# A change to a kernel

A Trainium2 kernel in raw Bass. Each change is traced through the code before it is run; then its result is given, and at the end why.

## The inputs

From the reference program:

~~~python
D_MODEL = 1024
BATCH = 1
SEQ = 512
DEPTH = 1
MEM_LEN = 256
BLOCK_Q = 128
SB_HEADS = 8
SB_HEAD_DIM = 64
DF_HEADS = 4
DF_HEAD_DIM = 64
MX_HEADS = 4
MX_HEAD_DIM = 128
SB_WIDTH = SB_HEADS * SB_HEAD_DIM
DF_WIDTH = DF_HEADS * 2 * DF_HEAD_DIM
MX_WIDTH = MX_HEADS * MX_HEAD_DIM
IN_WIDTH = 3 * SB_WIDTH + 3 * DF_WIDTH + MX_WIDTH
N_BRANCH = 3
ROPE_THETA = 500000.0
ROPE_DIM = DF_HEAD_DIM // 4
PEER_HEADS = 8
PEER_NKEYS = 128
PEER_EXPERTS = PEER_NKEYS * PEER_NKEYS
PEER_TOPK = 16
PEER_QDIM = 256
PEER_HALF = PEER_QDIM // 2
PEER_CHUNK = 128
LN_EPS = 1e-5
RMS_EPS = 1e-5
DEEPNORM_ALPHA = (2.0 * DEPTH) ** 0.25
DEEPNORM_BETA = (8.0 * DEPTH) ** -0.25
kernel_name = "hybrid_sb_diff_mem_peer_block"
_drawn_inputs = setup_inputs
def setup_inputs(seed: int = 0) -> dict:
    key = jax.random.key(seed)
    ks = jax.random.split(key, 24)
    f32 = jnp.float32
    nrm = lambda k, shape, s: jax.random.normal(k, shape, f32) * s
    D = D_MODEL
    x = nrm(ks[0], (BATCH, SEQ, D), 1.0)
    mem = nrm(ks[1], (BATCH, MEM_LEN, D), 1.0)
    offset = jax.random.randint(ks[2], (BATCH, 1), 0, 1024, dtype=jnp.int32)
    positions = offset + jnp.arange(SEQ, dtype=jnp.int32)[None, :]
    return {
        "x": x,
        "mem": mem,
        "positions": positions,
        "w_in": nrm(ks[3], (DEPTH, D, IN_WIDTH), D ** -0.5),
        "w_mem_kv": nrm(ks[4], (DEPTH, D, 2 * MX_WIDTH), D ** -0.5),
        "df_lambda": nrm(ks[5], (DEPTH, 4, DF_HEAD_DIM), 0.1),
        "df_norm_g": 1.0 + nrm(ks[6], (DEPTH, 2 * DF_HEAD_DIM), 0.02),
        "w_gate": nrm(ks[7], (DEPTH, D, N_BRANCH * D), D ** -0.5),
        "b_gate": nrm(ks[8], (DEPTH, N_BRANCH * D), 0.02),
        "w_br_sb": nrm(ks[9], (DEPTH, SB_WIDTH, D), SB_WIDTH ** -0.5),
        "w_br_df": nrm(ks[10], (DEPTH, DF_WIDTH, D), DF_WIDTH ** -0.5),
        "w_br_mx": nrm(ks[11], (DEPTH, MX_WIDTH, D), MX_WIDTH ** -0.5),
        "w_out": nrm(ks[12], (DEPTH, D, D), DEEPNORM_BETA * D ** -0.5),
        "ln1_g": 1.0 + nrm(ks[13], (DEPTH, D), 0.02),
        "ln1_b": nrm(ks[14], (DEPTH, D), 0.02),
        "w_query": nrm(ks[15], (DEPTH, D, PEER_HEADS * PEER_QDIM), D ** -0.5),
        "sub_keys": nrm(ks[16], (DEPTH, PEER_HEADS, 2, PEER_NKEYS, PEER_HALF), PEER_HALF ** -0.5),
        "u_tab": nrm(ks[17], (DEPTH, PEER_EXPERTS, D), D ** -0.5),
        "v_tab": nrm(ks[18], (DEPTH, PEER_EXPERTS, D), DEEPNORM_BETA),
        "ln2_g": 1.0 + nrm(ks[19], (DEPTH, D), 0.02),
        "ln2_b": nrm(ks[20], (DEPTH, D), 0.02),
    }
def setup_inputs(seed=0):
    import zlib
    import numpy as np
    out = dict(_drawn_inputs(seed))
    spreads = {}
    factors = {'df_norm_g': 3.083, 'b_gate': 4.426, 'ln2_g': 2.837, 'ln2_b': 2.949}
    for name, (base, spread) in spreads.items():
        noise = np.random.default_rng([zlib.crc32(name.encode()), seed]).standard_normal(out[name].shape)
        drawn = base * np.exp(spread * noise) if base else spread * noise
        out[name] = __import__('jax').numpy.asarray(drawn.astype(out[name].dtype))
    for name, factor in factors.items():
        out[name] = (out[name] * factor).astype(out[name].dtype)
    return out
~~~

## The kernel

This version passes the check below. Parts that the changes do not touch are left out, as marked.

~~~python
from contextlib import ExitStack
# ... lines 2 to 7 stand in the diff
ALU = mybir.AluOpType
ACT = mybir.ActivationFunctionType
AX_X = mybir.AxisListType.X
P = 128
T = 512
NT = T // P
D = 1024
KD = D // P
M = 256
NM = M // P
HD = 64
ROUNDS = 4
SEGS = 9
SBQ, SBK, SBV, DFQ, DFK, DFV, MXQ, MXK, MXV = range(SEGS)
UNITS = [SBQ, SBK, SBV, DFQ, DFK, "swap_q", "swap_k", DFV, MXQ, MXK, MXV]
NU = len(UNITS)
NB = 3
FT = D // P
# ... lines 26 to 31 stand in the diff
LN_EPS = 1e-5
RMS_EPS = 1e-5
ALPHA = 2.0 ** 0.25
# ... lines 35 to 38 left out
REGION_B = 15104
# ... lines 40 to 45 left out
NEG_BIG = -3.0e38
WIDTH = [T - P * kb for kb in range(NT)]
OFF = [sum(WIDTH[:kb]) for kb in range(NT)]
CAUSAL = sum(WIDTH)
C_IDENT, C_TRI, C_ONES, C_PERM = 0, P, 2 * P, 3 * P
# ... lines 51 to 56 left out
class Steps:
    def __init__(self):
        self.base, self.k = 0, 0
    def add(self):
# ... lines 61 to 64 left out
    def enter(self, i, per):
        self.start, self.per = self.base + self.k, per
        self.base, self.k = i * per + self.start, 0
# ... lines 68 to 70 left out
def build_layer(nc, xT_d, x_d, memT_d, pos_d, w_mix_d, lam_d, df_g_d, w_gate_d, b_gate_d, w_br_d,
                w_out_d, ln_d, w_query_d, keysT_d, uv_d, const_d, masks_d, out_d):
    ctx = ExitStack()
    with ctx:
        def sb(name, shape, dt=F32):
# ... lines 76 to 88 stand in the diff
        rope_r = region_a[:, at + 3 * T:at + 4 * T]
# ... lines 90 to 103 stand in the diff
        sb_aT = [part(CAUSAL) for _ in range(2)]
        soft_e = [part(T) for _ in range(2)]
        soft_l = [part(T) for _ in range(2)]
        df_p = [[part(T) for _ in range(2)] for _ in range(2)]
        df_pT = part(T)
        mx_pT = part(M)
        df_sq, df_on = part(T), part(T)
# ... lines 111 to 142 stand in the diff
        df_g = sb("df_g", [P, 1])
        df_g8 = sb("df_g8", [P, 1])
        lam_in = sb("lam_in", [P, 4, HD])
# ... lines 146 to 179 left out
        ident = const[:, C_IDENT:C_IDENT + P]
# ... lines 181 to 187 left out
        rope_sign = const[:, C_SIGN:C_SIGN + 1]
        bank = [ctx.enter_context(nc.psum_tensor(f"bank{b}", [P, 512], F32)) for b in range(8)]
        PROJ, SOFT, SCORE = bank[0:2], bank[2:4], bank[4:6]
# ... lines 191 to 203 stand in the diff
        negmax_ready, probs_ready = sem("negmax_ready"), sem("probs_ready")
        turned, turned_copied = sem("turned"), sem("turned_copied")
        sb_out_done, sb_out_copied = sem("sb_out_done"), sem("sb_out_copied")
        df_out_done, rms_ready, normed_ready = sem("df_out_done"), sem("rms_ready"), sem("normed_ready")
        mx_out_done, mx_out_used = sem("mx_out_done"), sem("mx_out_used")
# ... lines 209 to 224 stand in the diff
        negbest_ready, bestexp_ready, chosen_ready = sem("negbest_ready"), sem("bestexp_ready"), sem("chosen_ready")
        row_loaded = [sem(f"row_loaded{r}") for r in range(RING)]
        row_used = sem("row_used")
# ... lines 228 to 282 stand in the diff
                sp.dma_start(out_d[:, t, :], acc[:, t, :]).then_inc(out_stored, 16)
# ... lines 284 to 304 stand in the diff
                pe.wait_ge(unit_used, i * NU + (u + 2 if u == 0 else u + 1))
                if seg in ("swap_q", "swap_k"):
                    raw = UNITS.index(DFQ if seg == "swap_q" else DFK)
                    pe.wait_ge(unit_used, i * NU + raw + 1 + 2)
# ... lines 309 to 333 stand in the diff
                pe.matmul(out[:, 0:WIDTH[kb]], sb_kT[r, kb * P:(kb + 1) * P], sb_qT[r, kb * P:T],
                          start=True, stop=False)
                return pe.matmul(out[:, 0:P], masks[:, 0, :], masks[:, 1, :], start=False, stop=stop)
            def z_block(i, a, kb):
                n = a * NT + kb
                if n == 0:
                    pe.wait_ge(unit_used, i * NU + 2 + 2)
# ... lines 341 to 343 left out
            def stick_block(i, a, kb):
# ... lines 345 to 349 left out
                mm = pe.matmul(out[:, 0:WIDTH[kb]], neg_tri, softplus[a][:, OFF[kb]:OFF[kb] + WIDTH[kb]],
                               start=False, stop=(kb == NT - 1))
                for later in range(kb + 1, NT):
                    mm = pe.matmul(out[:, (later - kb) * P:WIDTH[kb]], neg_ones,
# ... lines 354 to 380 left out
            def turn_and_sum(i, t):
                pe.wait_ge(probs_ready, i * 2 * NT + 2 * t + 1)
                for kb in range(t + 1):
                    mm = pe.transpose(TURN[0][:, kb * P:(kb + 1) * P], df_p[t % 2][0][:, kb * P:(kb + 1) * P], ident)
                mm.then_inc(turned, 1)
                pe.wait_ge(probs_ready, i * 2 * NT + 2 * t + 2)
                for kb in range(NM):
                    mm = pe.transpose(TURN[1][:, kb * P:(kb + 1) * P], mx_p[t % 2][:, kb * P:(kb + 1) * P], ident)
# ... lines 389 to 392 left out
                for kb in range(t + 1):
                    mm = pe.matmul(SUM[:, t * P:(t + 1) * P], df_pT[:, kb * P:(kb + 1) * P],
                                   df_v[:, kb * P:(kb + 1) * P], start=(kb == 0), stop=(kb == t))
                mm.then_inc(df_out_done, 1)
                pe.wait_ge(turned_copied, i * (2 * NT + 1) + 2 * t + 2)
                for kb in range(NM):
                    mm = pe.matmul(MXOUT[:, t * P:(t + 1) * P], mem_v[:, kb * P:(kb + 1) * P],
                                   mx_pT[:, kb * P:(kb + 1) * P], start=(kb == 0), stop=(kb == NM - 1))
# ... lines 401 to 407 stand in the diff
                project(i, 2)
                z_block(i, 0, 0)
                z_block(i, 0, 1)
# ... lines 411 to 439 left out
                for t in range(NT):
                    mm = pe.transpose(TURN[0][:, t * P:(t + 1) * P], df_on[:, t * P:(t + 1) * P], ident)
                mm.then_inc(turned, 1)
# ... lines 443 to 452 stand in the diff
                    for k in range(ROUNDS):
# ... lines 454 to 484 stand in the diff
                if half == 0:
                    pe.wait_ge(keys_loaded, h * 16 + 16)
                    pe.wait_ge(query_copied, h * 2 + 2)
                    if head > 0:
                        pe.wait_ge(keyscore_copied, h * 2)
                for t in (2 * half, 2 * half + 1):
                    for u in range(2):
                        c = (t % 2) * 2 * NK + u * NK
                        mm = pe.matmul(KEYSCORE[half][:, c:c + NK], peer_qT[:, u, t * P:(t + 1) * P], keysT[:, u, :],
                                       start=True, stop=True)
                mm.then_inc(keyscore_done, 1)
            def sum_rows(h, t, e):
# ... lines 497 to 499 left out
                for n in range(2):
                    mm = pe.matmul(VSUM[t % 2][n][:, :], diag[:, e % RING, :],
                                   rows[:, e % RING, D + n * 512:D + (n + 1) * 512],
                                   start=(e == 0), stop=(e == TOPK - 1))
                mm.then_inc(row_used, 1)
            def experts(h, ahead):
# ... lines 506 to 518 stand in the diff
            with pe.Fori(0, HEADS - 1) as h:
                experts(h, True)
            experts(HEADS - 1, False)
        @block.scalar
        def _(act):
            steps = Steps()
            act.wait_ge(const_loaded, 16 * CONST_LOADS)
# ... lines 526 to 557 left out
            with act.Fori(0, ROUNDS) as i:
# ... lines 559 to 569 left out
                for t in range(NT):
                    ins = act.activation(df_sq[:, t * P:(t + 1) * P], SUM[:, t * P:(t + 1) * P], ACT.Square,
# ... lines 572 to 579 left out
            with act.Fori(0, FT) as f:
                for b in range(NB):
                    act.wait_ge(gate_done, f * NB + b + 1)
                    act.wait_ge(branch_used, f * NB + b + 1)
                    act.activation(gate[:, b, :], GATE[b][:, :], ACT.Sigmoid,
                                   bias=b_gate[:, b, bass.ds(f, 1)]).then_inc(gate_ready, 1)
            def rough_rstd(n):
                act.wait_ge(var_ready, n + 1)
                t = n % NT
                act.activation(ln_l[:, t:t + 1], ln_v[:, t:t + 1], ACT.Ln).then_inc(act_step, steps.add())
                act.wait_ge(act_step, steps.value())
                act.activation(ln_r[:, t:t + 1], ln_l[:, t:t + 1], ACT.Exp, scale=-0.5).then_inc(rstd_ready, 1)
# ... lines 592 to 601 stand in the diff
                    copy_x1T(t - 1)
            copy_x1T(NT - 1)
            def copy_queries(h, u):
                act.wait_ge(query_done, h * 2 + u + 1)
                act.activation(peer_qT[:, u, :], QUERY[u][:, :], ACT.Copy).then_inc(query_copied, 1)
            def copy_keyscores(h, half):
                act.wait_ge(keyscore_done, h * 2 + half + 1)
                act.activation(score[:, 2 * half:2 * half + 2],
                               KEYSCORE[half][:, :].rearrange("p (t u n) -> p t u n", t=2, u=2),
                               ACT.Copy).then_inc(keyscore_copied, 1)
# ... lines 612 to 650 left out
        def _(dve):
            steps = Steps()
            def then(ins):
                ins.then_inc(dve_step, steps.add())
                dve.wait_ge(dve_step, steps.value())
            dve.sem_inc(unit_used, 2)
# ... lines 657 to 662 stand in the diff
            for j in range(2):
                k, r = (rope_cos, rope_r) if j == 0 else (rope_cos, rope_k)
                then(dve.tensor_scalar(k, angle, 1.0 / TWO_PI, 0.25 * j, ALU.mult, ALU.add))
                then(dve.tensor_scalar(k, k, ROUND_MAGIC, None, ALU.add))
                then(dve.tensor_scalar(k, k, -ROUND_MAGIC, None, ALU.add))
                then(dve.scalar_tensor_tensor(r, k, -PI_A, angle, ALU.mult, ALU.add))
                then(dve.scalar_tensor_tensor(r, k, -PI_B, r, ALU.mult, ALU.add))
                then(dve.scalar_tensor_tensor(r, k, -PI_C, r, ALU.mult, ALU.add))
# ... lines 671 to 676 stand in the diff
            dve.wait_ge(sines_ready, 2)
            then(dve.tensor_scalar(rope_sin, rope_sin, rope_sign, None, ALU.mult))
# ... lines 679 to 681 left out
            def unit(i, u):
                seg, src = UNITS[u], PROJ[u % 2]
                dve.wait_ge(unit_done, i * NU + u + 1)
                if seg in (SBQ, DFQ):
                    dst = sb_qT if seg == SBQ else df_raw[0]
                    dve.tensor_scalar(dst, src[:, :], QSCALE, None, ALU.mult).then_inc(unit_used, 1)
                elif seg == MXQ:
                    dve.tensor_scalar(mx_qT, src[:, :], MXSCALE, None, ALU.mult).then_inc(unit_used, 1)
                elif seg in ("swap_q", "swap_k"):
                    raw = df_raw[seg == "swap_k"]
# ... lines 692 to 728 left out
            with dve.Fori(0, ROUNDS) as i:
# ... lines 730 to 760 left out
                dve.tensor_tensor(df_on.rearrange("p (t d) -> p t d", t=NT),
                                  SUM[:, :].rearrange("p (t d) -> p t d", t=NT),
                                  df_rms[:, :].unsqueeze(2).to_broadcast([P, NT, P]), ALU.mult).then_inc(normed_ready, 1)
                dve.wait_ge(turned, (i + 1) * (2 * NT + 1))
                dve.tensor_scalar(o_branch[:, 1, bass.ds(i, 1), :], TURN[0][:, :].rearrange("p (o t) -> p o t", o=1),
                                  df_g8[:, :], None, ALU.mult).then_inc(turned_copied, 1)
                dve.wait_ge(mx_out_done, i + 1)
                dve.tensor_copy(o_branch[:, 2, bass.ds(i, 1), :], MXOUT[:, :].rearrange("p (o t) -> p o t", o=1)
                                ).then_inc(mx_out_used, 1)
# ... lines 770 to 776 stand in the diff
                    dve.tensor_tensor(part_sum[:, b, :], gate[:, b, :], BRANCH[b][:, :],
                                      ALU.mult).then_inc(branch_used, 1)
# ... lines 779 to 786 stand in the diff
                for n in range(2):
                    ins = dve.bn_stats(stats[:, t, n, :], src[:, n * 512:(n + 1) * 512])
                then(ins)
                then(dve.bn_aggr(mean_var[:, t, :], stats[:, t, :, :].rearrange("p n c -> p (n c)")))
                dve.tensor_scalar(ln_v[:, t:t + 1], mean_var[:, t, 1:2], LN_EPS, None, ALU.add).then_inc(var_ready, 1)
            def normalise(src, t, n, gb):
                dve.wait_ge(rstd_ready, n + 1)
                r, v = ln_r[:, t:t + 1], ln_v[:, t:t + 1]
                then(dve.tensor_scalar(ln_t[:, t:t + 1], r, r, v, ALU.mult, ALU.mult))
                then(dve.tensor_scalar(ln_t[:, t:t + 1], ln_t[:, t:t + 1], -0.5, 1.5, ALU.mult, ALU.add))
                then(dve.tensor_tensor(ln_u[:, t:t + 1], ln_t[:, t:t + 1], r, ALU.mult))
# ... lines 798 to 818 stand in the diff
                def chosen_then(ins):
                    ins.then_inc(choose_step, chain.add())
                    dve.wait_ge(choose_step, chain.value())
                dve.wait_ge(keyscore_copied, h * 2 + t // 2 + 1)
                dve.sem_inc(choices_begun, 1)
                first, rest = slice(0, 8), slice(8, TOPK)
                s = score[:, t]
                for u in range(2):
                    ins = dve.max(top_v[:, u, first], s[:, u, :])
                chosen_then(ins)
                for u in range(2):
                    dve.max_index(top_i[:, u, first], top_v[:, u, first], s[:, u, :])
                    ins = dve.match_replace(score_cut[:, u, :], top_v[:, u, first], s[:, u, :], NEG_BIG)
                chosen_then(ins)
                for u in range(2):
                    ins = dve.max(top_v[:, u, rest], score_cut[:, u, :])
                chosen_then(ins)
                for u in range(2):
                    ins = dve.max_index(top_i[:, u, rest], top_v[:, u, rest], score_cut[:, u, :])
                ins = dve.tensor_tensor(cand.rearrange("p (i j) -> p i j", i=TOPK),
# ... lines 839 to 871 left out
            def experts(h, ahead):
                for t in range(NT):
# ... lines 874 to 885 left out
                    for n in range(2):
                        c = slice(n * 512, (n + 1) * 512)
                        ins = dve.tensor_tensor(acc[:, t, c], acc[:, t, c], VSUM[t % 2][n][:, :], ALU.add)
# ... lines 889 to 896 left out
            dve.wait_ge(ln2_loaded, 32)
            for t in range(NT):
                dve.wait_ge(vsum_used, (HEADS - 1) * NT + t + 1 + 2)
                variance(acc[:, t, :], t)
                normalise(acc[:, t, :], t, NT + t, ln2_gb).then_inc(out_ready, 1)
def kernel(**inputs):
    import ml_dtypes
    import numpy as np
    import concourse.bacc as bacc
# ... lines 906 to 912 stand in the diff
    w_br = np.stack([a["w_br_sb"][0], a["w_br_df"][0], a["w_br_mx"][0]])
    w_br = w_br.reshape(NB, ROUNDS, P, FT, P).transpose(3, 0, 2, 1, 4)
    arrays = {
        "xT": a["x"][0].T,
# ... lines 917 to 929 stand in the diff
        "uv": np.concatenate([a["u_tab"][0], a["v_tab"][0]], axis=1),
    }
    row, col = np.arange(P)[:, None], np.arange(P)[None, :]
    rope, half = HD // 4, HD // 8
# ... lines 934 to 959 left out
~~~

## The check

Each version is built for the chip and then run in the instruction-level simulator with its race detector on. The run must end, and the outputs must be finite and agree with the reference within bounds. A version can fail by a data race, a semaphore race, a deadlock, NaN or inf, wrong values, a read of memory that it has not written, or a refusal by the build. The simulator fills memory that was never written with NaN and refuses most reads of bytes that still belong to an earlier tile.

## Change 1, to the kernel above

~~~diff
--- before.py
+++ after.py
@@ -2,6 +2,7 @@
 import concourse.bass as bass
 from concourse import mybir
 F32 = mybir.dt.float32
+F32R = mybir.dt.float32r
 BF16 = mybir.dt.bfloat16
 U32 = mybir.dt.uint32
 I32 = mybir.dt.int32
@@ -26,6 +27,8 @@
 HEADS = 8
 NK = 128
 TOPK = 16
+WRING = 3
+WBLOCKS = ROUNDS * SEGS
 RING = 8
 GROUP = 2
 LAMBDA_INIT = 0.8 - 0.6
@@ -76,13 +79,17 @@
             return ctx.enter_context(nc.sbuf_tensor(name, shape, dt))
         def sem(name):
             return ctx.enter_context(nc.semaphore(name))
-        region_a = sb("region_a", [P, RING * 2 * D])
-        w_seg = [region_a[:, s * D:(s + 1) * D].rearrange("p (k c) -> p k c", k=KD) for s in range(SEGS)]
-        w_out = region_a[:, 0:KD * D].rearrange("p (k n) -> p k n", k=KD)
+        region_a_at = (nc.sbuf_base + 63) // 64 * 64
+        region_b_at = region_a_at + 4 * RING * 2 * D
+        sb("slab", [P, RING * 2 * D + REGION_B + 16])
+        def at_offset(name, shape, dt, offset):
+            return nc.alloc_sbuf_tensor_at(name, shape, dt, offset=offset)
+        region_a = at_offset("region_a", [P, RING * 2 * D], F32, region_a_at)
         rows = region_a[:, :].rearrange("p (r c) -> p r c", r=RING)
-        at = SEGS * D
-        memT = region_a[:, at:at + KD * M].rearrange("p (k m) -> p k m", k=KD)
-        at += KD * M
+        w_raw = region_a[:, 0:WRING * D].rearrange("p (j c) -> p j c", j=WRING)
+        w_hi = at_offset("w_hi", [P, WRING, D], F32R, region_a_at + 4 * WRING * D)
+        w_lo = at_offset("w_lo", [P, WRING, D], F32R, region_a_at + 8 * WRING * D)
+        at = 3 * WRING * D
         rope_cos = region_a[:, at:at + T]
         rope_sin = region_a[:, at + T:at + 2 * T]
         rope_k = region_a[:, at + 2 * T:at + 3 * T]
@@ -90,14 +97,18 @@
         at += 4 * T
         df_raw = [region_a[:, at + j * T:at + (j + 1) * T] for j in range(2)]
         at += 2 * T
-        assert at <= RING * 2 * D
-        region_b = sb("region_b", [P, REGION_B])
+        x_nat = region_a[:, at:at + NT * D].rearrange("p (t d) -> p t d", t=NT)
+        assert at + NT * D <= RING * 2 * D
+        region_b = at_offset("region_b", [P, REGION_B], F32, region_b_at)
         at = 0
         def part(n):
             nonlocal at
             at += n
             assert at <= REGION_B
             return region_b[:, at - n:at]
+        xT_raw = part(KD * T).rearrange("p (k t) -> p k t", k=KD)
+        memT_raw = part(KD * M).rearrange("p (k m) -> p k m", k=KD)
+        at = 0
         sb_qT, sb_kT, sb_v, df_v, mx_qT = part(T), part(T), part(T), part(T), part(T)
         mem_kT, mem_v = part(M), part(M)
         softplus = [part(CAUSAL) for _ in range(2)]
@@ -111,32 +122,35 @@
         mx_p = [part(M) for _ in range(2)]
         swapped = part(T)
         pos_i = swapped.bitcast(I32)
-        at = 0
-        x_nat = part(NT * D).rearrange("p (t d) -> p t d", t=NT)
+        mergedT_hi = at_offset("mergedT_hi", [P, FT, T], F32R, region_b_at)
+        mergedT_lo = at_offset("mergedT_lo", [P, FT, T], F32R, region_b_at + 4 * FT * T)
+        at = 2 * FT * T
         ln1_gb = part(2 * D).rearrange("p (j d) -> p j d", j=2)
+        gate = part(NB * T).rearrange("p (b t) -> p b t", b=NB)
+        part_sum = part(NB * T).rearrange("p (b t) -> p b t", b=NB)
+        w_br = part(NB * ROUNDS * P).rearrange("p (b k c) -> p b k c", b=NB, k=ROUNDS)
         at = 0
         acc = part(NT * D).rearrange("p (t d) -> p t d", t=NT)
-        ln2_gb = part(2 * D).rearrange("p (j d) -> p j d", j=2)
         w_q = part(2 * D).rearrange("p (u k c) -> p u k c", u=2, k=KD)
         keysT = part(2 * NK).rearrange("p (u n) -> p u n", u=2)
         peer_qT = part(2 * T).rearrange("p (u t) -> p u t", u=2)
-        score = part(NT * 2 * NK).rearrange("p (t u n) -> p t u n", t=NT, u=2)
         score_cut = part(2 * NK).rearrange("p (u n) -> p u n", u=2)
         cand, cand_cut = part(TOPK * TOPK), part(TOPK * TOPK)
+        assert at <= 2 * FT * T
+        at = 2 * FT * T
+        ln2_gb = part(2 * D).rearrange("p (j d) -> p j d", j=2)
+        score = part(NT * 2 * NK).rearrange("p (t u n) -> p t u n", t=NT, u=2)
         onehot = part(2 * TOPK * TOPK).rearrange("p (u e i) -> p u e i", u=2, e=TOPK)
         diag = part(RING * P).rearrange("p (e c) -> p e c", e=RING)
-        at = 0
-        part(NT * D + 2 * D)
-        gate = part(NB * T).rearrange("p (b t) -> p b t", b=NB)
-        part_sum = part(NB * T).rearrange("p (b t) -> p b t", b=NB)
-        xT = sb("xT", [P, KD, T])
+        xT_hi = sb("xT_hi", [P, KD, T], F32R)
+        xT_lo = sb("xT_lo", [P, KD, T], F32R)
+        memT_hi = sb("memT_hi", [P, KD * M], F32R)
+        memT_lo = sb("memT_lo", [P, KD * M], F32R)
+        memTs = [m[:, :].rearrange("p (k m) -> p k m", k=KD) for m in (memT_hi, memT_lo)]
+        wqs = [m[:, :].rearrange("p (u k c) -> p u k c", u=2, k=KD) for m in (memT_hi, memT_lo)]
         oT = sb("oT", [P, NB * ROUNDS * T])
         o_branch = oT[:, :].rearrange("p (b i t) -> p b i t", b=NB, i=ROUNDS)
-        x1T = oT[:, 0:KD * T].rearrange("p (k t) -> p k t", k=KD)
-        x1 = xT[:, :, :].rearrange("p k t -> p (k t)").rearrange("p (t d) -> p t d", t=NT)
-        mergedT = sb("mergedT", [P, FT, T])
-        w_gate = sb("w_gate", [P, NB, KD, P])
-        w_br = sb("w_br", [P, NB, ROUNDS, P])
+        x1 = oT[:, 0:NT * D].rearrange("p (t d) -> p t d", t=NT)
         b_gate = sb("b_gate", [P, NB, FT])
         const = sb("const", [P, NCONST])
         masks = sb("masks", [P, 3, P], BF16)
@@ -191,13 +205,17 @@
         TURN = [bank[6], bank[3]]
         SUM, MXOUT = bank[7], bank[2]
         GATE, BRANCH = [bank[0], bank[1], bank[4]], [bank[5], bank[2], bank[3]]
-        MIX = [[bank[0], bank[1]], [bank[4], bank[5]]]
-        XTURN = [bank[2], bank[3]]
+        MIX = [[bank[0], bank[1]], [bank[4], bank[5]], [bank[2], bank[3]], [bank[6], bank[7]]]
         VSUM = [[bank[0], bank[1]], [bank[4], bank[5]]]
         QUERY = [bank[2], bank[3]]
         KEYSCORE = [bank[6], bank[7]]
-        const_loaded, xT_loaded, memT_loaded = sem("const_loaded"), sem("xT_loaded"), sem("memT_loaded")
-        w_loaded = [sem(f"w_loaded{s}") for s in range(SEGS)]
+        const_loaded, memT_loaded = sem("const_loaded"), sem("memT_loaded")
+        xT_loaded = [sem(f"xT_loaded{k}") for k in range(KD)]
+        w_loaded = [sem(f"w_loaded{j}") for j in range(WRING)]
+        w_rounded, w_split = sem("w_rounded"), sem("w_split")
+        wq_rounded, wq_split = sem("wq_rounded"), sem("wq_split")
+        xT_rounded, xT_split, memT_rounded, memT_split = (sem("xT_rounded"), sem("xT_split"),
+                                                          sem("memT_rounded"), sem("memT_split"))
         unit_done, unit_used = sem("unit_done"), sem("unit_used")
         z_ready, softlog_ready, softplus_ready = sem("z_ready"), sem("softlog_ready"), sem("softplus_ready")
         score_ready, score_used = sem("score_ready"), sem("score_used")
@@ -209,16 +227,16 @@
         dve_step, act_step, choose_step = sem("dve_step"), sem("act_step"), sem("choose_step")
         angle_ready, sines_ready, lam_ready, lam_exp = (sem("angle_ready"), sem("sines_ready"),
                                                         sem("lam_ready"), sem("lam_exp"))
-        wg_loaded = [sem(f"wg_loaded{b}") for b in range(NB)]
         wb_loaded = [sem(f"wb_loaded{b}") for b in range(NB)]
         gate_done, gate_ready = sem("gate_done"), sem("gate_ready")
         branch_done, branch_used = sem("branch_done"), sem("branch_used")
         merged_ready = sem("merged_ready")
-        wout_loaded, xnat_loaded, ln1_loaded, ln2_loaded = (sem("wout_loaded"), sem("xnat_loaded"),
+        mix_block_done, xnat_loaded, ln1_loaded, ln2_loaded = (sem("mix_block_done"), sem("xnat_loaded"),
                                                             sem("ln1_loaded"), sem("ln2_loaded"))
         mix_done, mix_used = sem("mix_done"), sem("mix_used")
         var_ready, rstd_ready, x1_ready = sem("var_ready"), sem("rstd_ready"), sem("x1_ready")
-        x1_turned, x1T_ready, acc_ready = sem("x1_turned"), sem("x1T_ready"), sem("acc_ready")
+        x1_turned, x1T_rounded, x1T_split, acc_ready = (sem("x1_turned"), sem("x1T_rounded"),
+                                                        sem("x1T_split"), sem("acc_ready"))
         wq_loaded, keys_loaded = sem("wq_loaded"), sem("keys_loaded")
         query_done, query_copied = sem("query_done"), sem("query_copied")
         keyscore_done, keyscore_copied = sem("keyscore_done"), sem("keyscore_copied")
@@ -228,55 +246,63 @@
         hid_ready, gelu_ready, actw_ready, diag_ready = (sem("hid_ready"), sem("gelu_ready"),
                                                          sem("actw_ready"), sem("diag_ready"))
         vsum_used = sem("vsum_used")
-        gathers_begun, choices_begun = sem("gathers_begun"), sem("choices_begun")
+        pool_begun, choices_begun = sem("pool_begun"), sem("choices_begun")
         out_ready, out_stored = sem("out_ready"), sem("out_stored")
         block = ctx.enter_context(nc.Block())
         @block.sync
         def _(sp):
-            def load_seg(i, s):
-                sp.dma_start(w_seg[s], w_mix_d[i, s]).then_inc(w_loaded[s], 16)
+            def load_block(n, slot, src):
+                sp.dma_start(w_raw[:, slot, :], src).then_inc(w_loaded[slot], 16)
             sp.dma_start(const[:, :], const_d).then_inc(const_loaded, 16)
             sp.dma_start(pos_i, pos_d.partition_broadcast(P)).then_inc(const_loaded, 16)
-            load_seg(0, SBQ)
+            load_block(0, 0, w_mix_d[0, 0])
             for k in range(KD):
-                sp.dma_start(xT[:, k, :], xT_d[k * P:(k + 1) * P, :]).then_inc(xT_loaded, 16)
+                sp.dma_start(xT_raw[:, k, :], xT_d[k * P:(k + 1) * P, :]).then_inc(xT_loaded[k], 16)
+            load_block(1, 1, w_mix_d[0, 1])
             sp.dma_start(masks[:, :, :], masks_d).then_inc(const_loaded, 16)
-            load_seg(0, SBK)
+            load_block(2, 2, w_mix_d[0, 2])
             sp.dma_start(lam_in[:, :, :].rearrange("p a b -> p (a b)"),
                          lam_d.partition_broadcast(P)).then_inc(const_loaded, 16)
             sp.dma_start(df_g[:, :], df_g_d).then_inc(const_loaded, 16)
             sp.dma_start(b_gate[:, :, :], b_gate_d).then_inc(const_loaded, 16)
-            for s in range(SBV, SEGS):
-                load_seg(0, s)
-            sp.dma_start(memT, memT_d).then_inc(memT_loaded, 16)
-            for b in range(NB):
-                sp.dma_start(w_gate[:, b], w_gate_d[0, b]).then_inc(wg_loaded[b], 16)
-                sp.dma_start(w_br[:, b], w_br_d[0, b]).then_inc(wb_loaded[b], 16)
+            sp.dma_start(memT_raw, memT_d).then_inc(memT_loaded, 16)
+            sp.dma_start(x_nat, x_d).then_inc(xnat_loaded, 16)
+            for s in range(WRING, SEGS):
+                sp.wait_ge(w_split, s - WRING + 1)
+                load_block(s, s % WRING, w_mix_d[0, s])
             with sp.Fori(1, ROUNDS) as i:
                 for s in range(SEGS):
-                    sp.wait_ge(unit_done, i * NU - NU + UNITS.index(s) + 1)
-                    load_seg(i, s)
-            sp.wait_ge(unit_done, ROUNDS * NU)
-            sp.dma_start(w_out, w_out_d).then_inc(wout_loaded, 16)
+                    sp.wait_ge(w_split, i * SEGS + s - WRING + 1)
+                    load_block(i * SEGS + s, s % WRING, w_mix_d[i, s])
+            def load_gate(f, b):
+                sp.wait_ge(w_split, f * NB + b + WBLOCKS - WRING + 1)
+                load_block(0, b, w_gate_d[f, b])
+            for b in range(NB):
+                load_gate(0, b)
             sp.wait_ge(mx_out_used, ROUNDS + 1)
-            sp.dma_start(x_nat, x_d).then_inc(xnat_loaded, 16)
             for j in range(2):
                 sp.dma_start(ln1_gb[:, j, :], ln_d[j].partition_broadcast(P)).then_inc(ln1_loaded, 16)
+            for b in range(NB):
+                sp.dma_start(w_br[:, b], w_br_d[0, b]).then_inc(wb_loaded[b], 16)
             with sp.Fori(1, FT) as f:
                 for b in range(NB):
-                    sp.wait_ge(gate_done, f * NB - NB + b + 1)
-                    sp.dma_start(w_gate[:, b], w_gate_d[f, b]).then_inc(wg_loaded[b], 16)
+                    load_gate(f, b)
                     sp.wait_ge(branch_done, f * NB - NB + b + 1)
                     sp.dma_start(w_br[:, b], w_br_d[f, b]).then_inc(wb_loaded[b], 16)
-            sp.wait_ge(merged_ready, FT)
+            for f in range(FT):
+                n = WBLOCKS + FT * NB + f
+                sp.wait_ge(w_split, n - WRING + 1)
+                load_block(n, n % WRING, w_out_d[f])
+            sp.wait_ge(mix_done, NT)
             sp.dma_start(w_q, w_query_d[0]).then_inc(wq_loaded, 16)
             sp.dma_start(keysT, keysT_d[0]).then_inc(keys_loaded, 16)
             sp.wait_ge(x1_ready, NT)
             for j in range(2):
                 sp.dma_start(ln2_gb[:, j, :], ln_d[2 + j].partition_broadcast(P)).then_inc(ln2_loaded, 16)
             with sp.Fori(1, HEADS) as h:
+                sp.wait_ge(wq_split, h * 2)
+                sp.dma_start(w_q, w_query_d[h]).then_inc(wq_loaded, 16)
                 sp.wait_ge(keyscore_done, h * 2)
-                sp.dma_start(w_q, w_query_d[h]).then_inc(wq_loaded, 16)
                 sp.dma_start(keysT, keysT_d[h]).then_inc(keys_loaded, 16)
             for t in range(NT):
                 sp.wait_ge(out_ready, t + 1)
@@ -284,21 +310,73 @@
             sp.wait_ge(out_stored, 16 * NT)
         @block.gpsimd
         def _(pool):
-            def gather_tile(h, t):
+            def split_block(n, slot, uses):
+                pool.wait_ge(w_loaded[slot], uses * 16)
+                pool.sem_inc(pool_begun, 1)
+                pool.tensor_scalar(w_hi[:, slot, :], w_raw[:, slot, :], 1.0, 0.0, ALU.mult,
+                                   ALU.add).then_inc(w_rounded, 1)
+                pool.wait_ge(w_rounded, n + 1)
+                pool.tensor_tensor(w_lo[:, slot, :], w_raw[:, slot, :], w_hi[:, slot, :].bitcast(F32),
+                                   ALU.subtract).then_inc(w_split, 1)
+            def split_query(h, u):
+                hi, lo = (m[:, u].rearrange("p k c -> p (k c)") for m in wqs)
+                raw = w_q[:, u].rearrange("p k c -> p (k c)")
+                pool.wait_ge(wq_loaded, h * 16 + 16)
+                pool.sem_inc(pool_begun, 1)
+                pool.tensor_scalar(hi, raw, 1.0, 0.0, ALU.mult, ALU.add).then_inc(wq_rounded, 1)
+                pool.wait_ge(wq_rounded, h * 2 + u + 1)
+                pool.tensor_tensor(lo, raw, hi.bitcast(F32), ALU.subtract).then_inc(wq_split, 1)
+            def gather_tile(h, t, ahead):
                 pool.wait_ge(chosen_ready, h * NT + t + 1)
                 for e in range(TOPK):
                     n = (h * NT + t) * TOPK + e
                     pool.wait_ge(row_used, n + 1)
-                    pool.sem_inc(gathers_begun, 1)
+                    pool.sem_inc(pool_begun, 1)
                     pool.indirect_dma_start(rows[:, e % RING, :], None, uv_d,
                                             bass.IndirectOffsetOnAxis(ap=ids[:, t, e:e + 1], axis=0)
                                             ).then_inc(row_loaded[e % RING], 16)
-            pool.wait_ge(mix_done, NT)
-            with pool.Fori(0, HEADS) as h:
+                    if ahead and t == 0 and e in (3, 5):
+                        pool.wait_ge(query_done, h * 2 + (e - 3) // 2 + 1)
+                        split_query(h + 1, (e - 3) // 2)
+            for s in range(SEGS):
+                if s >= WRING:
+                    pool.wait_ge(unit_done, UNITS.index(s - WRING) + 1)
+                split_block(s, s % WRING, s // WRING + 1)
+            with pool.Fori(1, ROUNDS) as i:
+                for s in range(SEGS):
+                    before = UNITS.index(s - WRING) if s >= WRING else UNITS.index(s - WRING + SEGS) - NU
+                    pool.wait_ge(unit_done, i * NU + before + 1)
+                    split_block(i * SEGS + s, s % WRING, i * (SEGS // WRING) + s // WRING + 1)
+            for b in range(NB):
+                pool.wait_ge(unit_done, ROUNDS * NU - NB + b + 1)
+                split_block(WBLOCKS + b, b, WBLOCKS // WRING + 1)
+            with pool.Fori(1, FT) as f:
+                for b in range(NB):
+                    pool.wait_ge(gate_done, f * NB - NB + b + 1)
+                    split_block(f * NB + WBLOCKS + b, b, f + WBLOCKS // WRING + 1)
+            for f in range(FT):
+                n = WBLOCKS + FT * NB + f
+                if f < WRING:
+                    pool.wait_ge(gate_done, FT * NB - WRING + f + 1)
+                else:
+                    pool.wait_ge(mix_block_done, f - WRING + 1)
+                split_block(n, n % WRING, n // WRING + 1)
+            split_query(0, 0)
+            split_query(0, 1)
+            pool.wait_ge(mix_used, NT)
+            with pool.Fori(0, HEADS - 1) as h:
                 for t in range(NT):
-                    gather_tile(h, t)
+                    gather_tile(h, t, True)
+            for t in range(NT):
+                gather_tile(HEADS - 1, t, False)
         @block.tensor
         def _(pe):
+            def triple(out, left, right, start, stop):
+                pe.matmul(out, left[0], right[0], start=start, stop=False)
+                pe.matmul(out, left[0], right[1], start=False, stop=False)
+                return pe.matmul(out, left[1], right[0], start=False, stop=stop)
+            def w_parts(slot, k, n=P):
+                return [w[:, slot, k * n:(k + 1) * n] for w in (w_hi, w_lo)]
             def project(i, u):
                 seg = UNITS[u]
                 out = PROJ[u % 2]
@@ -309,25 +387,28 @@
                     mm = pe.matmul(out[:, :], swap_perm, df_raw[seg == "swap_k"], start=True, stop=True)
                     mm.then_inc(unit_done, 1)
                     return
-                pe.wait_ge(w_loaded[seg], i * 16 + 16)
-                w = w_seg[seg]
+                pe.wait_ge(w_split, i * SEGS + seg + 1)
+                slot = seg % WRING
+                cols = lambda m, k, t: [x[:, k, t * P:(t + 1) * P] for x in m]
+                whole = lambda m, k: [x[:, k, :] for x in m]
+                xTs = (xT_hi, xT_lo)
                 if seg in (SBV, DFV):
                     for t in range(NT):
                         for k in range(KD):
-                            mm = pe.matmul(out[:, t * P:(t + 1) * P], xT[:, k, t * P:(t + 1) * P], w[:, k, :],
-                                           start=(k == 0), stop=(k == KD - 1))
+                            mm = triple(out[:, t * P:(t + 1) * P], cols(xTs, k, t), w_parts(slot, k),
+                                        start=(k == 0), stop=(k == KD - 1))
                 elif seg == MXV:
                     for t in range(NM):
                         for k in range(KD):
-                            mm = pe.matmul(out[:, t * P:(t + 1) * P], memT[:, k, t * P:(t + 1) * P], w[:, k, :],
-                                           start=(k == 0), stop=(k == KD - 1))
+                            mm = triple(out[:, t * P:(t + 1) * P], cols(memTs, k, t), w_parts(slot, k),
+                                        start=(k == 0), stop=(k == KD - 1))
                 elif seg == MXK:
-                    pe.wait_ge(memT_loaded, 16)
+                    pe.wait_ge(memT_split, 1)
                     for k in range(KD):
-                        mm = pe.matmul(out[:, 0:M], w[:, k, :], memT[:, k, :], start=(k == 0), stop=(k == KD - 1))
+                        mm = triple(out[:, 0:M], w_parts(slot, k), whole(memTs, k), start=(k == 0), stop=(k == KD - 1))
                 else:
                     for k in range(KD):
-                        mm = pe.matmul(out[:, :], w[:, k, :], xT[:, k, :], start=(k == 0), stop=(k == KD - 1))
+                        mm = triple(out[:, :], w_parts(slot, k), whole(xTs, k), start=(k == 0), stop=(k == KD - 1))
                 mm.then_inc(unit_done, 1)
             def head_scores(out, a, kb, stop):
                 r = slice(a * HD, (a + 1) * HD)
@@ -401,7 +482,7 @@
                 if t == NT - 1:
                     mm.then_inc(mx_out_done, 1)
             pe.wait_ge(const_loaded, 16 * CONST_LOADS)
-            pe.wait_ge(xT_loaded, 16 * KD)
+            pe.wait_ge(xT_split, KD)
             with pe.Fori(0, ROUNDS) as i:
                 project(i, 0)
                 project(i, 1)
@@ -443,10 +524,11 @@
             pe.wait_ge(mx_out_used, ROUNDS + 1)
             with pe.Fori(0, FT) as f:
                 for b in range(NB):
-                    pe.wait_ge(wg_loaded[b], f * 16 + 16)
+                    pe.wait_ge(w_split, f * NB + b + WBLOCKS + 1)
                     pe.wait_ge(gate_ready, f * NB + b + 1)
                     for k in range(KD):
-                        mm = pe.matmul(GATE[b][:, :], w_gate[:, b, k, :], xT[:, k, :], start=(k == 0), stop=(k == KD - 1))
+                        mm = triple(GATE[b][:, :], w_parts(b, k), [xT_hi[:, k, :], xT_lo[:, k, :]],
+                                    start=(k == 0), stop=(k == KD - 1))
                     mm.then_inc(gate_done, 1)
                     pe.wait_ge(wb_loaded[b], f * 16 + 16)
                     pe.wait_ge(branch_used, f * NB + b + 1)
@@ -454,31 +536,32 @@
                         mm = pe.matmul(BRANCH[b][:, :], w_br[:, b, k, :], o_branch[:, b, k, :],
                                        start=(k == 0), stop=(k == ROUNDS - 1))
                     mm.then_inc(branch_done, 1)
-            pe.wait_ge(wout_loaded, 16)
             pe.wait_ge(merged_ready, FT)
-            def turn_x1(t):
+            pe.wait_ge(gate_ready, FT * NB + NB)
+            for f in range(FT):
+                n = WBLOCKS + FT * NB + f
+                pe.wait_ge(w_split, n + 1)
+                for t in range(NT):
+                    for c in range(2):
+                        mm = triple(MIX[t][c][:, :], [m[:, f, t * P:(t + 1) * P] for m in (mergedT_hi, mergedT_lo)],
+                                    w_parts(n % WRING, c, 512), start=(f == 0), stop=(f == FT - 1))
+                    if f == FT - 1:
+                        mm.then_inc(mix_done, 1)
+                if f < FT - 1:
+                    mm.then_inc(mix_block_done, 1)
+            for t in range(NT):
                 pe.wait_ge(x1_ready, t + 1)
-                pe.wait_ge(x1T_ready, 2 * t + 1)
                 for k in range(KD):
-                    mm = pe.transpose(XTURN[k // 4][:, (k % 4) * P:(k % 4 + 1) * P], x1[:, t, k * P:(k + 1) * P], ident)
+                    mm = pe.transpose(MIX[t][k // 4][:, (k % 4) * P:(k % 4 + 1) * P], x1[:, t, k * P:(k + 1) * P], ident)
                     if k % 4 == 3:
                         mm.then_inc(x1_turned, 1)
-            for t in range(NT):
-                pe.wait_ge(mix_used, t + 1)
-                for n in range(2):
-                    for f in range(FT):
-                        mm = pe.matmul(MIX[t % 2][n][:, :], mergedT[:, f, t * P:(t + 1) * P],
-                                       w_out[:, f, n * 512:(n + 1) * 512], start=(f == 0), stop=(f == FT - 1))
-                mm.then_inc(mix_done, 1)
-                if t >= 1:
-                    turn_x1(t - 1)
-            turn_x1(NT - 1)
             def query_matmuls(h, first, n):
                 for j in range(first, first + n):
                     u, k = j // KD, j % KD
-                    if j == 0:
-                        pe.wait_ge(wq_loaded, h * 16 + 16)
-                    mm = pe.matmul(QUERY[u][:, :], w_q[:, u, k, :], x1T[:, k, :], start=(k == 0), stop=(k == KD - 1))
+                    if k == 0:
+                        pe.wait_ge(wq_split, h * 2 + u + 1)
+                    mm = triple(QUERY[u][:, :], [w[:, u, k, :] for w in wqs], [xT_hi[:, k, :], xT_lo[:, k, :]],
+                                start=(k == 0), stop=(k == KD - 1))
                     if k == KD - 1:
                         mm.then_inc(query_done, 1)
             def key_scores(h, half, head=1):
@@ -506,13 +589,12 @@
                 for t in range(NT):
                     for e in range(TOPK):
                         sum_rows(h, t, e)
-                        if ahead and t == 0 and e < 8:
-                            query_matmuls(h + 1, 2 * e, 2)
-                        if ahead and t == 0 and e in (9, 10):
-                            key_scores(h + 1, e - 9)
+                        if ahead and t == 0 and 2 <= e < 10:
+                            query_matmuls(h + 1, 2 * (e - 2), 2)
+                        if ahead and t == 0 and e in (12, 13):
+                            key_scores(h + 1, e - 12)
             pe.sem_inc(row_used, RING)
-            pe.wait_ge(x1T_ready, 2 * NT + 1)
-            pe.wait_ge(mix_used, NT + 2)
+            pe.wait_ge(x1T_split, 2 * NT)
             query_matmuls(0, 0, 2 * KD)
             key_scores(0, 0, head=0)
             key_scores(0, 1, head=0)
@@ -592,10 +674,9 @@
             def copy_x1T(t):
                 for half in range(2):
                     act.wait_ge(x1_turned, 2 * t + half + 1)
-                    act.activation(x1T[:, 4 * half:4 * half + 4, t * P:(t + 1) * P],
-                                   XTURN[half][:, :].rearrange("p (k c) -> p k c", k=4), ACT.Copy
-                                   ).then_inc(x1T_ready, 1)
-            act.sem_inc(x1T_ready, 1)
+                    act.activation(xT_hi[:, 4 * half:4 * half + 4, t * P:(t + 1) * P],
+                                   MIX[t][half][:, :].rearrange("p (k c) -> p k c", k=4), ACT.Copy
+                                   ).then_inc(x1T_rounded, 1)
             for t in range(NT):
                 rough_rstd(t)
                 if t >= 1:
@@ -657,6 +738,12 @@
             dve.sem_inc(softplus_ready, 2)
             dve.sem_inc(mx_out_used, 1)
             dve.wait_ge(const_loaded, 16 * CONST_LOADS)
+            for k in range(KD):
+                dve.wait_ge(xT_loaded[k], 16)
+                dve.tensor_copy(xT_hi[:, k, :], xT_raw[:, k, :]).then_inc(xT_rounded, 1)
+                dve.wait_ge(xT_rounded, k + 1)
+                dve.tensor_tensor(xT_lo[:, k, :], xT_raw[:, k, :], xT_hi[:, k, :].bitcast(F32),
+                                  ALU.subtract).then_inc(xT_split, 1)
             pos_f, angle = df_raw[0], df_raw[1]
             then(dve.tensor_copy(pos_f, pos_i))
             then(dve.tensor_scalar(angle, pos_f, inv_freq, None, ALU.mult))
@@ -671,6 +758,11 @@
                 if j == 1:
                     then(dve.tensor_scalar(r, r, TWO_PI / 4, None, ALU.add))
                 dve.tensor_scalar(r, r, PI_TOP, -PI_TOP, ALU.min, ALU.max).then_inc(angle_ready, 1)
+            dve.wait_ge(memT_loaded, 16)
+            dve.tensor_copy(memTs[0], memT_raw).then_inc(memT_rounded, 1)
+            dve.wait_ge(memT_rounded, 1)
+            dve.tensor_tensor(memTs[1], memT_raw, memTs[0].bitcast(F32), ALU.subtract).then_inc(memT_split, 1)
+            dve.wait_ge(memT_split, 1)
             then(dve.tensor_tensor(lam_pr[:, :, :], lam_in[:, 0:4:2, :], lam_in[:, 1:4:2, :], ALU.mult))
             dve.tensor_reduce(lam_s[:, :], lam_pr[:, :, :], AX_X, ALU.add).then_inc(lam_ready, 1)
             then(dve.tensor_scalar(df_g8[:, :], df_g[:, :], 1.0 - LAMBDA_INIT, None, ALU.mult))
@@ -770,7 +862,7 @@
                 steps.leave(ROUNDS)
             dve.sem_inc(branch_used, NB)
             with dve.Fori(0, FT) as f:
-                steps.enter(f, 1)
+                steps.enter(f, 3)
                 for b in range(NB):
                     dve.wait_ge(gate_ready, f * NB + b + 1 + NB)
                     dve.wait_ge(branch_done, f * NB + b + 1)
@@ -779,8 +871,10 @@
                     dve.wait_ge(branch_used, f * NB + b + 1 + NB)
                     if b == 1:
                         then(dve.tensor_tensor(part_sum[:, 0, :], part_sum[:, 0, :], part_sum[:, 1, :], ALU.add))
-                dve.tensor_tensor(mergedT[:, bass.ds(f, 1), :], part_sum[:, 0:1, :], part_sum[:, 2:3, :],
-                                  ALU.add).then_inc(merged_ready, 1)
+                then(dve.tensor_tensor(part_sum[:, 0:1, :], part_sum[:, 0:1, :], part_sum[:, 2:3, :], ALU.add))
+                then(dve.tensor_copy(mergedT_hi[:, bass.ds(f, 1), :], part_sum[:, 0:1, :]))
+                dve.tensor_tensor(mergedT_lo[:, bass.ds(f, 1), :], part_sum[:, 0:1, :],
+                                  mergedT_hi[:, bass.ds(f, 1), :].bitcast(F32), ALU.subtract).then_inc(merged_ready, 1)
                 dve.wait_ge(merged_ready, f + 1)
                 steps.leave(FT)
             def variance(src, t):
@@ -798,21 +892,29 @@
                 then(dve.tensor_scalar(src, src, mean_var[:, t, 0:1], ln_u[:, t:t + 1], ALU.subtract, ALU.mult))
                 then(dve.tensor_tensor(src, src, gb[:, 0, :], ALU.mult))
                 return dve.tensor_tensor(src, src, gb[:, 1, :], ALU.add)
-            dve.sem_inc(mix_used, 2)
+            def low_x1T(t):
+                for half in range(2):
+                    dve.wait_ge(x1T_rounded, 2 * t + half + 1)
+                    c = (slice(None), slice(4 * half, 4 * half + 4), slice(t * P, (t + 1) * P))
+                    dve.tensor_tensor(xT_lo[c], MIX[t][half][:, :].rearrange("p (k c) -> p k c", k=4),
+                                      xT_hi[c].bitcast(F32), ALU.subtract).then_inc(x1T_split, 1)
             dve.wait_ge(xnat_loaded, 16)
             dve.wait_ge(ln1_loaded, 32)
             for t in range(NT):
                 dve.wait_ge(mix_done, t + 1)
                 for n in range(2):
                     c = slice(n * 512, (n + 1) * 512)
-                    ins = dve.scalar_tensor_tensor(x1[:, t, c], x_nat[:, t, c], ALPHA, MIX[t % 2][n][:, :],
+                    ins = dve.scalar_tensor_tensor(x1[:, t, c], x_nat[:, t, c], ALPHA, MIX[t][n][:, :],
                                                    ALU.mult, ALU.add)
                 ins.then_inc(mix_used, 1)
-                dve.wait_ge(mix_used, t + 1 + 2)
+                dve.wait_ge(mix_used, t + 1)
                 variance(x1[:, t, :], t)
                 normalise(x1[:, t, :], t, t, ln1_gb).then_inc(x1_ready, 1)
                 dve.wait_ge(x1_ready, t + 1)
                 dve.tensor_scalar(acc[:, t, :], x1[:, t, :], ALPHA, None, ALU.mult).then_inc(acc_ready, 1)
+                if t >= 1:
+                    low_x1T(t - 1)
+            low_x1T(NT - 1)
             def choose(h, t):
                 dve.sem_clear(choose_step)
                 chain = Steps()
@@ -906,7 +1008,6 @@
     from concourse import mybir as mb
     from concourse.bass_utils import run_bass_kernel_spmd
     a = {k: np.asarray(v) for k, v in inputs.items()}
-    cols = ROUNDS * P
     w_in = a["w_in"][0].reshape(KD, P, 7, ROUNDS, P).transpose(3, 2, 1, 0, 4)
     w_kv = a["w_mem_kv"][0].reshape(KD, P, 2, ROUNDS, P).transpose(3, 2, 1, 0, 4)
     w_gate = a["w_gate"][0].reshape(KD, P, NB, FT, P).transpose(3, 2, 1, 0, 4)
@@ -917,13 +1018,13 @@
         "x": a["x"][0].reshape(NT, P, D).transpose(1, 0, 2),
         "memT": a["mem"][0].T.reshape(KD, P, M).transpose(1, 0, 2),
         "pos": a["positions"][0],
-        "w_mix": np.concatenate([w_in, w_kv], axis=1),
+        "w_mix": np.concatenate([w_in, w_kv], axis=1).reshape(ROUNDS, SEGS, P, KD * P),
         "lam": a["df_lambda"][0].reshape(-1),
         "df_g": a["df_norm_g"][0].reshape(P, 1),
-        "w_gate": w_gate,
+        "w_gate": w_gate.reshape(FT, NB, P, KD * P),
         "b_gate": a["b_gate"][0].reshape(NB, FT, P).transpose(2, 0, 1),
         "w_br": w_br,
-        "w_out": a["w_out"][0].reshape(KD, P, D).transpose(1, 0, 2),
+        "w_out": a["w_out"][0].reshape(FT, P, D),
         "ln": np.stack([a["ln1_g"][0], a["ln1_b"][0], a["ln2_g"][0], a["ln2_b"][0]]),
         "w_query": a["w_query"][0].reshape(KD, P, HEADS, 2, P).transpose(2, 1, 3, 0, 4),
         "keysT": a["sub_keys"][0].transpose(0, 3, 1, 2),
~~~

### Trace

1. The diff, hunk by hunk.
 - Names F32R, WRING=3 and WBLOCKS=36 are added.
 - region_a and region_b become views over a `slab`. A 3-slot ring `w_raw`/`w_hi`/`w_lo` replaces the segment weights. `x_nat` moves to region_a; `xT_raw`/`memT_raw`, `mergedT_hi/lo`, `gate`, `part_sum` and `w_br` move into region_b; `x1` moves into oT.
 - `MIX` takes all 8 banks and `XTURN` goes.
 - Semaphores w_split, wq_split, xT_split, memT_split, x1T_split and mix_block_done are added.
 - SP streams blocks, and gpsimd splits them into hi and lo.
 - PE uses `triple`, makes f the outer mix loop, and shifts query and key work to later e.
 - ACT writes `xT_hi`; DVE splits x, mem, merged and x1T. Host shapes are flattened.

2. Region_a in floats: raw 0–3072, hi to 6144, lo to 9216, rope to 11264, df_raw to 12288, x_nat to 16384. The limit is 8·2048 = 16384, so the assertion holds with equality. Slab: 4·(16384+15104+16) bytes, with 64 spare bytes against at most 63 of alignment. Removed outside it: 16384+16384+12288+6144 = 51200 bytes. Added: 32768+16384+64 = 49216. Total use falls.

3. Do the raw inputs in region_b (0–6144) meet live data? The listed attention parts sum to 15104, so `swapped`, which carries `pos_i`, sits at 14592–15104, clear of them. `sb_qT` (0–512) is first written by DVE's `unit`, after `dve.wait_ge(memT_split, 1)` in the same stream. The PE's z_block waits for unit_used, so softplus and sb_aT writers also follow it.

4. The ring. Block n uses slot n%3. SP reloads slot s%3 after `sp.wait_ge(w_split, s - WRING + 1)`: block 3 needs w_split ≥ 1, which is block 0's lo operation finished, and gpsimd had waited on w_rounded. For round i, uses = 3i + s//3 + 1, equal to n//3+1. Gates: n = 36+3f+b, slot b, uses f+13. w_out: n = 60+f, slot f%3. Each slot semaphore has one load in flight.

5. May gpsimd overwrite hi/lo that the PE still reads? s=3 waits unit_done ≥ 1. Round 1, s=0: before = 8−11 = −3, so unit_done ≥ 9, which is MXQ of round 0. Gate b=0: 44−3+1 = 42 = 33+9, MXQ of round 3. Gate f=1, b=0: gate_done ≥ 1. w_out f=0: gate_done ≥ 22, the f=7, b=0 gate. f=7: mix_block_done ≥ 5, after block 4 in the same slot. All match the last reader.

6. Can these waits form a circle? SP issues the x, mem and x_nat loads before its first w_split wait. In the ring, a PE unit that reads a weight block needs its split; the split needs an earlier unit and a load; the load needs an earlier split. In the gate loop, load (1,0) needs w_split ≥ 37, gate (0,0), and the next load follows branch_done 1. Every arrow points backwards.

7. Region_b in the mix: mergedT_hi 0–4096, lo to 8192, ln1_gb to 10240, gate to 11776, part_sum to 13312, w_br to 14848. ln1_gb and w_br cover soft_e, soft_l, df_on, mx_p and parts of df_sq and swapped. SP loads them after `sp.wait_ge(mx_out_used, ROUNDS + 1)`, the last DVE copy of attention. gate and part_sum are written after PE work that itself waited on mx_out_used.

8. acc (0–4096) lies on mergedT_hi, yet mix_done for t=0 fires while f=7 still runs for t=1..3. Does acc[:,0] hit a live read? acc[:,t] covers hi blocks 2t and 2t+1. Pending reads are hi block 7 (3584–4096), inside acc[:,3], which needs mix_done 4. TensorE matmuls complete in program order, so blocks 0–6 are finished. w_q, on mergedT_lo, waits `sp.wait_ge(mix_done, NT)`.

9. Banks. MIX[0..3] covers 0,1 / 4,5 / 2,3 / 6,7, each a full-bank group with start at f=0. The Trainium skill's PSUM page says a starting matmul clears written-bits over its whole bank; no bank here holds two open groups. Before reuse, `pe.wait_ge(gate_ready, FT * NB + NB)` covers ACT's reads, and merged_ready 8 covers DVE's. SUM and TURN readers precede that in DVE order. The removed mix_used waits guarded bank reuse that no longer happens before the transposes, and those wait for x1_ready.

10. x1T: ACT reads MIX[t][half] after x1_turned; DVE reads the same bank only after x1T_rounded, so they never share a bank at once. ACT runs rough_rstd(1) then copy 0; DVE runs normalise(1) then low_x1T(0). No cycle. low_x1T has one PSUM input. Queries wait x1T_split 8.

11. DVE counts: per f, `then` runs once at b==1 and twice after, matching enter(f, 3). mix_used loses its offset of 2, and its waits use t+1 and NT accordingly.

12. Experts. split_query(h+1,0) follows gather e=3 and waits query_done 2h+1; the PE wants it at e=2. Gather 3 needs row_used ≥ n+1 with RING=8 added, so it depends only on the previous tile; e=5 likewise. SP loads w_q[h+1] at wq_split ≥ 2(h+1). So the PE is served. Queries now finish at e=5 and e=9, key scores at 12 and 13, later than before. The unchanged ACT and DVE lines that consume them are left out; where they stand relative to later gelu, diag or choose work cannot be checked.

13. Is the gather into rows safe over w_raw, hi/lo and x_nat? `pool.wait_ge(mix_used, NT)` follows DVE's x_nat reads and the PE's mixes. The hi/lo operands are all written as F32R and the matmul pairs share that dtype; gpsimd touches SBUF only. Host reshapes give k·128 columns per block and f-major w_out, matching w_parts.

14. No fault is found in printed lines. The riskiest new access is acc over mergedT_hi, closed by the f-outer order with mix_done at f=7. The remaining doubt is the unseen ACT/DVE order in step 12, and F32R handling on gpsimd. The forecast is that the version passes.

Verdict before the run: it passes the check (chance of passing: 77 in 100).

### Result

The version passed the check.

## Why change 1 passed

A near version failed with a data race:

~~~text
RaceCondition: Single-core race (core 0)
READ(region_b_52) without proper synchronization with prior op WRITE(region_b_52) that updates keys_loaded to 16, but this READ only waited on keys_loaded >= 0. The prior op is SDMA packets on HWDGE queue of SP (qSPDynamicHW) engines 0,1,2,3,4,5,6,7,8,9,10,11,12,13,14,15 (#111 on engine 0).
Prior Instruction I-253 :  SP DMACopy out=[dt.float32@region_b_52_set+8192:[[15104, 128], [1, 256]]] in=[dt.float32@in_keysT_set:[[256, 128], [1, 256]]] queue=qSPDynamicHW mode=Copy oob_is_err=True cce_op=AluOpType.bypass single_packet=False ant_dge_precooked=True  update:S[keys_loaded]+=16
[cut]
~~~

From that version to this one (the hunks that bear on the fault; 5 others are left out):

~~~diff
--- before.py
+++ after.py
@@ -132,11 +132,13 @@
         at = 0
         acc = part(NT * D).rearrange("p (t d) -> p t d", t=NT)
-        ln2_gb = part(2 * D).rearrange("p (j d) -> p j d", j=2)
         w_q = part(2 * D).rearrange("p (u k c) -> p u k c", u=2, k=KD)
         keysT = part(2 * NK).rearrange("p (u n) -> p u n", u=2)
         peer_qT = part(2 * T).rearrange("p (u t) -> p u t", u=2)
-        score = part(NT * 2 * NK).rearrange("p (t u n) -> p t u n", t=NT, u=2)
         score_cut = part(2 * NK).rearrange("p (u n) -> p u n", u=2)
         cand, cand_cut = part(TOPK * TOPK), part(TOPK * TOPK)
+        assert at <= 2 * FT * T
+        at = 2 * FT * T
+        ln2_gb = part(2 * D).rearrange("p (j d) -> p j d", j=2)
+        score = part(NT * 2 * NK).rearrange("p (t u n) -> p t u n", t=NT, u=2)
         onehot = part(2 * TOPK * TOPK).rearrange("p (u e i) -> p u e i", u=2, e=TOPK)
         diag = part(RING * P).rearrange("p (e c) -> p e c", e=RING)
~~~

The place most likely to break was the expert-phase layout of region_b, over buffers the mix phase still uses. SP issues `sp.dma_start(keysT, keysT_d[0])` after only `sp.wait_ge(mix_done, NT)`. At that point mergedT (floats 0–8192) is dead, but ln1_gb (8192–10240) is still read by DVE's `normalise(x1[:, t, :], t, t, ln1_gb)`, which itself starts only after mix_done.

In the near version acc, ln2_gb and w_q filled 0–8192, so keysT lay at 8192–8448, on ln1_gb. The message names that write: `region_b_52_set+8192`, 256 long, from in_keysT. The reader is cut off; likely it is normalise's `gb[:, 0, :]` multiply, which waits on nothing in keys_loaded.

Here w_q takes 4096–6144, keysT 6144–6400, and the later parts end at exactly 8192, held by `assert at <= 2 * FT * T`. ln2_gb takes over 8192–10240, but its load waits for `sp.wait_ge(x1_ready, NT)`, after the last ln1_gb read. Score starts at 10240, beyond ln1_gb.

The deciding rule comes from the code's offsets and waits, with the message confirming the near layout: a load onto bytes that a compute engine reads has to be ordered after their last reader, here by its wait.

On a chip. No chip run of this version is shown, and a pass in the simulator leaves that open.

The trace in hindsight. One clause of step 1 is false, without effect on the forecast: `gate` and `part_sum` do not move into region_b, since they were parts of it before and only change their offsets there. Step 8 came nearest to the risk: it checked acc and w_q against mergedT, with correct numbers, and closed them with mix_done. It did not place keysT at 6144–6400 or ln2_gb at 8192–10240, and no step tested ln1_gb's reads against those loads, so the risk the near version exposed was not closed. Step 12 and part of step 3's softplus order rested on left-out lines; the pass settles step 12's order and step 14's F32R doubt for the simulator only.

To carry over. When buffers of successive phases are overlaid at new offsets, compute each loaded range and check that the load's wait covers the last reader of every old buffer beneath it, not only the largest one.
